# A change to a kernel

A Trainium2 kernel in raw Bass. Each change is traced through the code before it is run; then its result is given, and at the end why.

## The inputs

From the reference program:

~~~python
D_MODEL = 1024
BATCH = 1
SEQ = 512
DEPTH = 2
DEC_BATCH = 1
DEC_SEQ = 512
PAST_LEN = 128
N_META = 16
N_MIXERS = 2
N_ATTN_LAYERS = (DEPTH + 1) // 2
N_SSD_LAYERS = DEPTH // 2
EPS = 1e-6
MLA_HEADS = 16
QK_NOPE_DIM = 64
QK_ROPE_DIM = 32
QK_HEAD_DIM = QK_NOPE_DIM + QK_ROPE_DIM
V_HEAD_DIM = 64
Q_LORA_RANK = 384
KV_LORA_RANK = 256
ROPE_BASE = 10000.0
Q_BLOCK = 128
D_INNER = 2 * D_MODEL
SSD_HEAD_DIM = 64
SSD_HEADS = D_INNER // SSD_HEAD_DIM
SSD_GROUPS = 4
HEADS_PER_GROUP = SSD_HEADS // SSD_GROUPS
D_STATE = 128
D_CONV = 5
CONV_DIM = D_INNER + 2 * SSD_GROUPS * D_STATE
CHUNK = 128
META_PAD = CHUNK - N_META
FFN_HIDDEN = -(-8 * D_MODEL // (3 * 256)) * 256
kernel_name = 'hybrid_mla_ssd_encoder'
~~~

The reference program's inputs, by name, type and shape:

~~~text
x_prompt: float32 [1, 512, 1024]
x_sample: float32 [1, 512, 1024]
meta_tokens: float32 [16, 1024]
mix_norm: float32 [2, 1024]
ffn_norm: float32 [2, 1024]
mla_w_in: float32 [1, 1024, 672]
mla_q_norm: float32 [1, 384]
mla_kv_norm: float32 [1, 256]
mla_w_q_up: float32 [1, 384, 1536]
mla_w_kv_up: float32 [1, 256, 2048]
mla_q_head_norm: float32 [1, 96]
mla_k_head_norm: float32 [1, 96]
mla_w_out: float32 [1, 1024, 1024]
ssd_w_in: float32 [1, 1024, 5184]
ssd_conv_w: float32 [1, 5, 3072]
ssd_conv_b: float32 [1, 3072]
ssd_dt_bias: float32 [1, 2, 32]
ssd_a_log: float32 [1, 2, 32]
ssd_d: float32 [1, 32]
ssd_norm: float32 [1, 2048]
ssd_w_out: float32 [1, 2048, 1024]
ffn_w_gate: float32 [2, 1024, 2816]
ffn_w_up: float32 [2, 1024, 2816]
ffn_w_down: float32 [2, 2816, 1024]
final_norm: float32 [1024]
~~~

## The kernel

This version passes the check below. Parts that the changes do not touch are left out, as marked.

~~~python
import math
from contextlib import ExitStack, contextmanager
import numpy as np
import concourse.bass as bass
from concourse import mybir
F32 = mybir.dt.float32
F32R = mybir.dt.float32r
I32 = mybir.dt.int32
ALU = mybir.AluOpType
ACT = mybir.ActivationFunctionType
AX_X = mybir.AxisListType.X
AX_XY = mybir.AxisListType.XY
P = 128
D_MODEL = 1024
N_META = 16
SEQ = 512
NSEQ = 2
L = N_META + SEQ
T = NSEQ * L
# ... lines 20 to 22 left out
NB = 3
NT = T // NB
CB = NC // NB
KD = D_MODEL // P
EPS = 1e-6
HEADS, NOPE, ROPE, VD = 16, 64, 32, 64
QK = NOPE + ROPE
PAIRS = HEADS // 2
Q_RANK, KV_RANK = 384, 256
KQ, KKV = Q_RANK // P, KV_RANK // P
D_INNER, GROUPS, D_STATE, D_CONV, SHEADS, SP_ = 2048, 4, 128, 5, 32, 64
CONV_TILES = (D_INNER + 2 * GROUPS * D_STATE) // P
Z_TILES = D_INNER // P
TILES_PER_GROUP = Z_TILES // GROUPS
# ... lines 37 to 45 left out
WINS = WIN + NSEQ
HALF = 4
# ... lines 48 to 52 left out
CW = 106
KB = 5
KW = NSEQ * KB
QHALF = L // 2
# ... lines 57 to 63 stand in the diff
U_OUT = KD
U_FFN = F_TILES * 3
U_DT = 1
# ... lines 67 to 76 left out
def unit_qk(p):
    return U0_PAIR + 3 * (p // 2) + 2 * (p % 2)
def unit_v(g):
    return U0_PAIR + 3 * g + 1
# ... lines 81 to 90 left out
NCOLS = _n
C_IDENT, C_PAIR, C_UPPER, C_LOWER, C_ONES, C_STRICT_LOWER, C_STRICT_UPPER, C_MASK = (P * k for k in range(8))
B_FFN1, B_LAST = 1, 1
# ... lines 94 to 100 stand in the diff
        self.seen, self.made, self.running = {}, {}, []
    def _value(self, which, sem):
        n = (self.seen, self.made)[which].get(sem.name, 0)
# ... lines 104 to 107 left out
    def want(self, sem, k=1):
        self.seen[sem.name] = self.seen.get(sem.name, 0) + k
        return self._value(0, sem)
    def ahead(self, sem, k=1):
        return self._value(0, sem) + k
    def adds(self, sem, k=1):
        self.made[sem.name] = self.made.get(sem.name, 0) + k
        return k
# ... lines 116 to 133 left out
def banks(ap):
    return ap.rearrange("p (b n) -> p b n", b=NB)
def seqs(ap):
    return ap.rearrange("p (s n) -> p s n", s=NSEQ)
# ... lines 138 to 163 stand in the diff
    return w // CPS * L + N_META + w % CPS * CK if w < WIN else (w - WIN) * L
def real(ap):
    return seqs(ap)[:, :, N_META:]
def encoder(nc, tensors):
    base = ExitStack()
    def sem(name):
        return base.enter_context(nc.semaphore(name))
    def sb(name, shape, dt=F32, stack=None):
        return (stack or base).enter_context(nc.sbuf_tensor(name, shape, dt))
# ... lines 173 to 179 left out
    Whi = [sb(f"Whi{s}", [P, BLK, P], F32R) for s in range(2)]
    Wlo = [sb(f"Wlo{s}", [P, BLK, P], F32R) for s in range(2)]
    H = sb("H", [P, KD, T])
# ... lines 183 to 189 stand in the diff
    RT = sb("RT", [P, 3, WINS])
    KS = sb("KS", [CW, 2, KW])
    SMAX = sb("SMAX", [CW, NSEQ, KB])
    ident = const[:, C_IDENT:C_IDENT + P]
    ident_ch = const[0:CH, C_IDENT:C_IDENT + CH]
    pair_sum = const[:, C_PAIR:C_PAIR + P]
    upper = const[:, C_UPPER:C_UPPER + P]
    lower = const[:, C_LOWER:C_LOWER + P]
    strict_lower = const[:, C_STRICT_LOWER:C_STRICT_LOWER + P]
    is_meta = upper[:, N_META - 1:N_META]
    one = const[:, C_ONES:C_ONES + 1]
# ... lines 201 to 203 left out
    def col(name, k=0, n=1):
        return cols[:, COLS[name] + k:COLS[name] + k + n]
    def stat(k):
        return STAT[:, k, :]
    def tok(k, n=1):
        return TOK[:, k, :] if n == 1 else TOK[:, k:k + n, :]
    low = ExitStack()
    Uhi, Ulo = sb("Uhi", [P, KD, T], F32R, low), sb("Ulo", [P, KD, T], F32R, low)
    with ExitStack() as s:
        Chi, Clo = sb("Chi", [P, KQ + KKV, T], F32R, s), sb("Clo", [P, KQ + KKV, T], F32R, s)
        KR = [sb(f"KR{h}", [P, T], F32, s) for h in range(2)]
        with ExitStack() as s2:
            SSQ = [sb(f"SSQ{k}", [P, T], F32, s2) for k in range(2)]
            CF = [sb(f"CF{k}", [P, T], F32, s2) for k in range(2)]
        with ExitStack() as s2:
# ... lines 219 to 225 stand in the diff
        Ohi, Olo = sb("Ohi", [P, KD, T], F32R, s), sb("Olo", [P, KD, T], F32R, s)
    with ExitStack() as s:
        GATE, SILU, HID = (sb(n, [P, T], F32, s) for n in ("GATE", "SILU", "HID"))
        HIDhi, HIDlo = sb("HIDhi", [P, F_STEP, T], F32R, s), sb("HIDlo", [P, F_STEP, T], F32R, s)
# ... lines 230 to 259 left out
    with ExitStack() as s:
        STF, STB = sb("STF", [P, CPS, GC], F32, s), sb("STB", [P, CPS - 1, GC], F32, s)
# ... lines 262 to 269 left out
    LHS = [LHS0, LHS1]
    TA, TB = ([t[:, k * GC:(k + 1) * GC] for k in range(2)] for t in (SQ, SS))
    KX = RMS[:, 0:GC]
# ... lines 273 to 278 stand in the diff
        return PS[at:at + parts, NB * b:NB * b + NB, 0:n]
    def by_head(ap):
        return ap.rearrange("p (h n) -> p h n", h=HPG)
# ... lines 282 to 295 left out
    w_full = [sem(f"w_full{s}") for s in range(2)]
# ... lines 297 to 300 left out
    vec_steps, act_steps, pool_steps = sem("vec_steps"), sem("act_steps"), sem("pool_steps")
# ... lines 302 to 304 left out
    hi_ready, u_ready = sem("hi_ready"), sem("u_ready")
    sq_full, sq_free, sum_ready = sem("sq_full"), sem("sq_free"), sem("sum_ready")
    stat_full, row_ready = sem("stat_full"), sem("row_ready")
    scan_free = sem("scan_free")
# ... lines 309 to 318 stand in the diff
    out_ready, out_done = sem("out_ready"), sem("out_done")
    yc_ready, ys_ready, xt_full, xt_taken = (sem(n) for n in ("yc_ready", "ys_ready", "xt_full", "xt_taken"))
    xt_out, bc_out = ([sem(f"{n}{k}") for k in range(2)] for n in ("xt_out", "bc_out"))
# ... lines 322 to 338 left out
    def _(sp):
# ... lines 340 to 344 left out
        def load_z(group, q):
            u, v = V_Z + group * TILES_PER_GROUP, V_Z + group * TILES_PER_GROUP + q
            sp.wait_ge(w_full[v % 2], c.want(w_full[v % 2]))
# ... lines 348 to 351 left out
        def load_out(n):
            v, u = V_OUT + n, U0_SSD_OUT + n // (NSEQ * CPS) * CPS + n % CPS // 2
            sp.wait_ge(w_full[v % 2], c.want(w_full[v % 2]))
            at = n % 2 * HALF * P
# ... lines 356 to 358 left out
        def load_groups(i):
            g, s, k = i // NSEQ, i % NSEQ, i % 2
            cs, at = slice(s * CPS, (s + 1) * CPS), s * L + N_META
# ... lines 362 to 445 left out
        with sp.Fori(0, U_FFN // 2) as i, \
# ... lines 447 to 449 left out
            for k in range(2):
                s = (V_FFN1 + k) % 2
                sp.wait_ge(w_full[s], c.want(w_full[s]))
                load(i * 2 + (U0_FFN1 + k), s)
    @block.gpsimd
    def _(pool):
        c = Counts()
        def split(s, loads=1):
            pool.wait_ge(raw_full[s], c.want(raw_full[s], 16 * loads))
            pool.wait_ge(w_free[s], c.want(w_free[s]))
            pool.tensor_tensor(Whi[s][:], Wraw[s][:], ones.unsqueeze(1).broadcast_to([P, BLK, P]), ALU.mult)\
                .then_inc(pool_steps, c.adds(pool_steps))
            pool.wait_ge(pool_steps, c.given(pool_steps))
            pool.tensor_tensor(Wlo[s][:], Wraw[s][:], Whi[s][:].bitcast(F32), ALU.subtract)\
                .then_inc(w_full[s], c.adds(w_full[s]))
        def split_units(u0, n):
            per = {pool_steps: 2, w_full[0]: 1, w_full[1]: 1}
            with pool.Fori(0, n // 2) as i, \
# ... lines 468 to 470 left out
                for k in range(2):
                    split((u0 + k) % 2)
            if n % 2:
# ... lines 474 to 484 stand in the diff
                                   ones.unsqueeze(1).broadcast_to([P, 2 * KKV, P]), ALU.mult)\
                    .then_inc(pool_steps, c.adds(pool_steps))
# ... lines 487 to 497 stand in the diff
        def low_part(n):
            s = (V_OUT + n) % 2
            pool.wait_ge(raw_full[s], c.want(raw_full[s], 16))
            pool.wait_ge(whi_ready, n + 1)
            pool.tensor_tensor(Wlo[s][:], Wraw[s][:], Whi[s][:].bitcast(F32), ALU.subtract)\
                .then_inc(w_full[s], c.adds(w_full[s]))
# ... lines 504 to 527 left out
        def other_terms(n):
            i, k = divmod(n, CPS)
            if k < CPS - 1:
                pool.wait_ge(o_taken, READS * i + 2 * k + 2)
                pool.tensor_tensor(TA[n % 2], TA[n % 2], TB[n % 2], ALU.add).then_inc(pool_steps, c.adds(pool_steps))
# ... lines 533 to 560 left out
    def _(pe):
        c = Counts()
        now = {"slot": None, "release": None}
        def mm(out, lhsT, rhs, start=True, stop=True):
            ins = pe.matmul(out, lhsT, rhs, start=start, stop=stop, skip_group_check=True)
            if now["release"] is not None:
                ins.then_inc(w_free[now["release"]], c.adds(w_free[now["release"]]))
                now["release"] = None
            return ins
# ... lines 570 to 583 left out
        def real_product(out, blocks, Xhi, Xlo, kts, at, ready=None):
# ... lines 585 to 636 left out
        def wait_prep(*use):
            if PREP[use]:
                pe.wait_ge(prep_taken, PREP[use])
# ... lines 640 to 642 left out
        prepared = PS[:, A_PREP:A_PREP + NB, 0:NT]
        pieces = [(w, lo, min(hi, key_start(w) + CW)) for w in range(KW)
# ... lines 645 to 657 stand in the diff
                now["release"] = now["slot"]
        def project_v(g, part):
            s = unit_v(g) % 2
            if part == 0:
                pe.wait_ge(w_full[s], c.want(w_full[s]))
            wait_prep("v", g, part)
            for w in range(6 * part, (6, KW)[part]):
                i = w - 6 * part
                for kt in range(KKV):
                    for p, (Xs, W) in enumerate(((Chi, Whi), (Chi, Wlo), (Clo, Whi))):
                        ins = mm(PS[0:CW, A_PREP + i // 2, i % 2 * 2 * P:(i % 2 + 1) * 2 * P],
                                 Xs[:, KQ + kt, key_start(w):key_start(w) + CW], W[s][:, kt:2 * KKV:KKV, :],
                                 start=(kt == 0 and p == 0), stop=(kt == KKV - 1 and p == 2))
            ins.then_inc(prep_full, 1)
# ... lines 672 to 678 stand in the diff
            pe.wait_ge(q_squared, x + 1)
            wait_stats("q", x)
            sums_by_part(A_STAT, 0, SQ, mask((M_QE, M_QO)[x % 2])).then_inc(stats_full, 1)
        def spread(factor):
# ... lines 683 to 685 left out
            ins.then_inc(prep_full, 1)
        def spread_keys(x):
            pe.wait_ge(ks_ready, x // 2 + 1)
            wait_prep("ks", x)
            spread(KS[:, x % 2, :])
        def spread_queries(x):
            pe.wait_ge(qs_ready, x + 1)
            wait_prep("qs", x)
            spread(TOK[:, K_QS, :])
        def block_scores(x, s, b):
# ... lines 696 to 705 stand in the diff
            pe.wait_ge(prep_taken, PREP["max", x, s, KB - 1] + 1)
            wait_stats("max", x, s)
            pe.transpose(PS[0:KB, A_STAT, 0:CW], SMAX[:, s, :], ident[0:CW, 0:CW]).then_inc(stats_full, 1)
        def scores(t):
            m, b = divmod(t, KB)
# ... lines 711 to 713 left out
            if t % PER_HEAD == 0:
                pe.wait_ge(k_lo, x + 1)
                pe.wait_ge(q_lo, x + 1)
            if b == 0 and h == 0:
                pe.wait_ge(stats_taken, STATS["max", x, s] + 1)
            at = key_start(KB * s + b)
            of = slice(s * L + h * QHALF, s * L + (h + 1) * QHALF)
# ... lines 721 to 723 left out
            mm(out, KLO[x % 2][:, at:at + CW], QHI[x % 2][:, of], start=False, stop=False)
            mm(out, MINUS[:], SHIFT[:, m // 2 % SHIFTS, h * QHALF:(h + 1) * QHALF], start=False).then_inc(sc_full, 1)
        def outputs(t):
            m, b = divmod(t, KB)
            x, s = m // 4, m // 2 % 2
# ... lines 729 to 736 stand in the diff
                      PT[:, t % PROBS, :], start=(b == 0), stop=(b == KB - 1), skip_group_check=True).then_inc(pv_done, 1)
# ... lines 738 to 747 stand in the diff
        for j in range(-1, HEADS):
            nxt, after = j + 1, j + 2
            for i in range(PER_HEAD):
                t = j * PER_HEAD + i
# ... lines 752 to 782 stand in the diff
            outputs(t)
        now["slot"] = None
# ... lines 785 to 789 left out
        def feed_forward(u0, b0, meta):
# ... lines 791 to 818 left out
            sums_by_token(0, SS, one).then_inc(stat_full, c.adds(stat_full))
# ... lines 820 to 890 left out
        def cumulative_sums():
# ... lines 892 to 895 left out
            at = (WINS + NSEQ) * SHEADS
# ... lines 897 to 1072 left out
    def _(act):
# ... lines 1074 to 1086 left out
        def take_rms(b):
# ... lines 1088 to 1090 left out
            act.sem_inc(grp_free[b], 1)
            act.sem_inc(rms_ready, 1)
        act.dma_start(cols[:], cols_d).then_inc(const_in, 16)
        act.dma_start(const[:], const_d).then_inc(const_in, 16)
        for k in range(KD):
            act.dma_start(H[:, k, :], x_d[k]).then_inc(x_in[k], 16)
        act.dma_start(trig_k, trig_d[2]).then_inc(trig_in, 16)
        for s in (*w_free, *grp_free):
            act.sem_inc(s, 1)
        act.wait_ge(const_in, c.want(const_in, 16 * 2))
        gain_and_squares("mix0", lambda k: act.wait_ge(x_in[k], c.want(x_in[k], 16)))
        for m in range(KQ + KKV):
# ... lines 1103 to 1106 left out
            act.activation(banks(CF[b][:]), group(b), ACT.Copy).then_inc(act_steps, c.adds(act_steps))
            act.wait_ge(act_steps, c.given(act_steps))
            act.sem_inc(grp_free[b], 1)
            gain = col("q_norm", m) if m < KQ else col("kv_norm", m - KQ)
            act.activation(Chi[:, m, :], CF[b][:], ACT.Copy, scale=gain).then_inc(hi_ready, c.adds(hi_ready))
# ... lines 1112 to 1114 left out
        act.activation(banks(CF[1][:]), group(1), ACT.Copy).then_inc(act_steps, c.adds(act_steps))
        act.wait_ge(act_steps, c.given(act_steps))
        act.sem_inc(grp_free[1], 1)
        act.wait_ge(sum_ready, c.want(sum_ready))
        act.activation(SQ[:], CF[1][:], ACT.Square).then_inc(rope_sq, c.adds(rope_sq))
        act.wait_ge(to_scalar[0], c.want(to_scalar[0]))
        act.activation(banks(KR[0][NOPE:P, :]), group(0, parts=P - NOPE, at=NOPE), ACT.Copy)\
            .then_inc(act_steps, c.adds(act_steps))
# ... lines 1123 to 1126 left out
        for k in range(2):
            act.dma_start(trig_q[:, k, :], trig_d[k]).then_inc(trig_in, 16)
        act.activation(SHIFT[:].rearrange("p s l -> p (s l)"), one.broadcast_to([P, SHIFTS * L]), ACT.Copy, scale=0.0)\
# ... lines 1130 to 1146 stand in the diff
                act.wait_ge(q_hi, x)
                act.wait_ge(q_lo, x)
            act.activation(banks(QR[:]), prepared, ACT.Copy).then_inc(prep_taken, 1)
            act.wait_ge(prep_taken, PREP["q", x] + 1)
            if x:
                act.wait_ge(stats_full, STATS["q", x - 1] + 1)
            act.activation(SQ[:], QR[:], ACT.Square).then_inc(q_squared, 1)
        def high_k(x):
            act.wait_ge(prep_taken, PREP["ks", x] + 1)
            if x >= 2:
                act.wait_ge(sc_full, (x - 1) * PER_HEAD)
            act.activation(KHI[x % 2][:], SS[:], ACT.Copy).then_inc(k_hi, 1)
        def high_q(x):
            act.wait_ge(prep_taken, PREP["qs", x] + 1)
            act.activation(QHI[x % 2][:], QR[:], ACT.Copy).then_inc(q_hi, 1)
        def exponentials_of(t):
            act.wait_ge(sc_full, t + 1)
# ... lines 1164 to 1170 stand in the diff
            for i in range(PER_HEAD):
# ... lines 1172 to 1188 stand in the diff
        for k in range(KD):
            act.dma_start(H[:, k, :], x_d[k]).then_inc(x_in[k], 16)
        gain_and_squares("ffn0", lambda k: act.wait_ge(h_ready, c.want(h_ready)))
        def feed_forward(b, n):
# ... lines 1193 to 1196 left out
            def split(k):
                act.wait_ge(hid_ready, c.want(hid_ready))
                act.activation(HIDhi[:, k, 0:n], HID[:, 0:n], ACT.Copy).then_inc(hid_hi, c.adds(hid_hi))
# ... lines 1200 to 1213 left out
        act.wait_ge(hi_ready, c.given(hi_ready))
        for k in range(KD):
            act.dma_start(saved_d[k], H[:, k, :]).then_inc(h_saved, 16)
        act.wait_ge(to_scalar[1], c.want(to_scalar[1]))
        act.activation(banks(XC[0:2 * SHEADS, :]), group(1, parts=2 * SHEADS), ACT.Copy)\
            .then_inc(act_steps, c.adds(act_steps))
        act.wait_ge(act_steps, c.given(act_steps))
        act.sem_inc(grp_free[1], 1)
        act.sem_inc(dt_raw, 1)
        act.wait_ge(to_scalar[0], c.want(to_scalar[0]))
        act.activation(real(RMS[:]), real_group(0), ACT.Copy).then_inc(act_steps, c.adds(act_steps))
        act.activation(seqs(RMS[:])[:, :, 0:N_META],
                       PS[:, NSEQ, 0:NSEQ * N_META].rearrange("p (s n) -> p s n", s=NSEQ), ACT.Copy)\
            .then_inc(act_steps, c.adds(act_steps))
# ... lines 1228 to 1318 left out
        def high_rows(r, j):
# ... lines 1320 to 1322 left out
            act.activation(YThi[:, j, :], PS[:, (4, 6, 7, 4)[j], :], ACT.Copy,
                           scale=col("ssd_norm", r // NSEQ * TILES_PER_GROUP + j)).then_inc(t_hi, 1)
# ... lines 1325 to 1367 left out
    def _(vec):
# ... lines 1369 to 1404 left out
        def part_sum(bank, k, n=1):
            ap = PS[0:CW, bank, k * KW:(k + n) * KW]
            return ap if n == 1 else ap.rearrange("p (k w) -> p k w", w=KW)
        def step(ins):
            ins.then_inc(vec_steps, c.adds(vec_steps))
            vec.wait_ge(vec_steps, c.given(vec_steps))
        def rms_factor(width):
# ... lines 1412 to 1416 left out
            vec.sem_inc(row_ready, 1)
# ... lines 1418 to 1420 left out
        for m in range(KQ + KKV):
            vec.wait_ge(hi_ready, c.want(hi_ready))
            gain = col("q_norm", m) if m < KQ else col("kv_norm", m - KQ)
            vec.scalar_tensor_tensor(Clo[:, m, :], CF[m % 2][:], gain, Chi[:, m, :].bitcast(F32),
                                     ALU.mult, ALU.subtract).then_inc(u_ready, c.adds(u_ready))
# ... lines 1426 to 1445 left out
        step(vec.scalar_tensor_tensor(tok(K_RR), part_sum(STAT_BANK, 3), 1.0 / QK, tok(K_R1SQ), ALU.mult, ALU.mult))
        vec.sem_inc(row_ready, 1)
        step(vec.tensor_scalar(tok(K_RR), tok(K_RR), EPS, None, ALU.add))
        step(vec.tensor_copy(tok(K_BV), tok(K_B)))
        for w in range(KB - 1, KW, KB):
# ... lines 1451 to 1472 stand in the diff
                ins = vec.tensor_tensor(V[g % 2][:, w0:w1, :, h * P:h * P + VD], of[:, :, :, h, :],
                                        TOK[:, K_BV, w0:w1].unsqueeze(2).unsqueeze(3).broadcast_to([CW, w1 - w0, 2, VD]),
                                        ALU.mult)
                if h:
                    ins.then_inc(prep_taken, 1)
                else:
                    ins.then_inc(vec_steps, c.adds(vec_steps))
        def key_factors(p):
            vec.wait_ge(stats_full, STATS["k", p] + 1)
            vec.tensor_tensor(tok(K_V, 2), part_sum(A_STAT, 0, 2), pairwise(K_B2), ALU.mult).then_inc(stats_taken, 1)
            vec.wait_ge(stats_taken, STATS["k", p] + 1)
            step(vec.tensor_tensor(tok(K_V, 2), tok(K_V, 2), pairwise(K_RR), ALU.add))
            rsqrt(tok(K_KF, 2), tok(K_V, 2), tok(K_TMP, 2))
# ... lines 1486 to 1491 stand in the diff
            vec.wait_ge(stats_taken, STATS["q", x] + 1)
            step(vec.tensor_scalar(tok(K_V), tok(K_V), EPS, None, ALU.add))
            if x:
                vec.wait_ge(prep_full, PREP["qs", x - 1] + 1)
            rsqrt(tok(K_QS), tok(K_V), tok(K_TMP))
            step(vec.scalar_tensor_tensor(tok(K_QS), tok(K_QS), 1.0 / math.sqrt(QK), tok(K_A), ALU.mult, ALU.mult))
            vec.sem_inc(qs_ready, 1)
        def scale_keys(x):
            vec.wait_ge(prep_full, PREP["ks", x] + 1)
            if x:
                vec.wait_ge(k_hi, x)
                vec.wait_ge(k_lo, x)
            vec.wait_ge(stats_full, STATS["k", x // 2] + 1)
            vec.tensor_tensor(banks(SS[:]), banks(KR[x % 2][:]), prepared, ALU.mult).then_inc(prep_taken, 1)
        def scale_queries(x):
            vec.wait_ge(prep_full, PREP["qs", x] + 1)
            vec.wait_ge(q_turned, x + 1)
            vec.tensor_tensor(banks(QR[:]), banks(QR[:]), prepared, ALU.mult).then_inc(prep_taken, 1)
        def low_k(x):
            vec.wait_ge(k_hi, x + 1)
            vec.tensor_tensor(KLO[x % 2][:], SS[:], KHI[x % 2][:].bitcast(F32), ALU.subtract).then_inc(k_lo, 1)
        def low_q(x):
            vec.wait_ge(q_hi, x + 1)
            vec.tensor_tensor(QLO[x % 2][:], QR[:], QHI[x % 2][:].bitcast(F32), ALU.subtract).then_inc(q_lo, 1)
        def block_maximum(x, s, b):
# ... lines 1517 to 1523 stand in the diff
            vec.wait_ge(stats_full, STATS["max", x, s] + 1)
            if n >= SHIFTS:
                vec.wait_ge(sc_full, 2 * KB * (n - SHIFTS + 1))
            whole = (KB - 1) * CW
            vec.tensor_tensor(SHIFT[0:KB, n % SHIFTS, 0:whole].rearrange("p (b q) -> p b q", q=CW),
                              PS[0:KB, A_STAT, 0:CW].unsqueeze(1).broadcast_to([KB, KB - 1, CW]),
                              ident[0:KB, 0:KB - 1].unsqueeze(2).broadcast_to([KB, KB - 1, CW]), ALU.mult)\
                .then_inc(vec_steps, c.adds(vec_steps))
            vec.tensor_tensor(SHIFT[0:KB, n % SHIFTS, whole:L], PS[0:KB, A_STAT, CW - (L - whole):CW],
                              ident[0:KB, KB - 1:KB].broadcast_to([KB, L - whole]), ALU.mult).then_inc(stats_taken, 1)
        def take_attended(m):
            x, s, h = m // 4, m // 2 % 2, m % 2
            even = x % 2 == 0
# ... lines 1537 to 1587 stand in the diff
            if final:
                ins.then_inc(vec_steps, c.adds(vec_steps))
                vec.wait_ge(vec_steps, c.given(vec_steps))
                vec.sem_inc(grp_free[b], 1)
                vec.sem_inc(h_ready, 1)
# ... lines 1593 to 1598 left out
        def feed_forward(b0, after, meta):
            b = [b0]
            n = T if meta else NSEQ * SEQ
            of = group if meta else real_group
# ... lines 1603 to 1608 left out
            def add_down(m, g, final):
# ... lines 1610 to 1612 left out
                if final:
                    ins.then_inc(vec_steps, c.adds(vec_steps))
                    vec.wait_ge(vec_steps, c.given(vec_steps))
                    vec.sem_inc(grp_free[g], 1)
                    vec.sem_inc(h_ready, 1)
                else:
                    ins.then_inc(grp_free[g], c.adds(grp_free[g]))
            def gate(g):
# ... lines 1621 to 1624 left out
                vec.sem_inc(grp_free[g], 1)
                vec.sem_inc(gate_ready, 1)
# ... lines 1627 to 1672 left out
        for at, n, bank in ((0, WIN, NB * b), (WIN, NSEQ, NB * b + 1)):
# ... lines 1674 to 1679 left out
        def conv(t, g):
# ... lines 1681 to 1691 left out
            for tap in (0, 1, 3, 4):
                off = tap - mid
                to = slice(max(0, -off), L - max(0, off))
                of = slice(max(0, off), L - max(0, -off))
# ... lines 1696 to 1732 left out
        at = WINS * SHEADS
# ... lines 1734 to 1784 left out
        def take_state(i, q):
            J = JOBS * i + q
            vec.wait_ge(s_full, J + 1)
            bank = PS[:, 4 if q % 2 or q == 0 else 5, :]
# ... lines 1789 to 1793 left out
            to = STF[:, (q + 1) // 2, :] if q % 2 else behind(i, 3 - q // 2)
# ... lines 1795 to 1929 left out
def head_order(h, v):
    nope, rope = v[..., :NOPE], v[..., NOPE:]
# ... lines 1932 to 1948 left out
def weight_stream(a):
    w_in = a["mla_w_in"][0]
    rope = w_in[:, Q_RANK + KV_RANK:]
    rope = np.concatenate([rope, swapped(rope)] * 2, 1)
# ... lines 1953 to 2037 left out
~~~

## The check

Each version is built for the chip and then run in the instruction-level simulator with its race detector on. The run must end, and the outputs must be finite and agree with the reference within bounds. A version can fail by a data race, a semaphore race, a deadlock, NaN or inf, wrong values, a read of memory that it has not written, or a refusal by the build. The simulator fills memory that was never written with NaN and refuses most reads of bytes that still belong to an earlier tile. The race detector takes semaphore waits and drains, with what follows from them, as order. Queue order serves between TensorE's matmuls and transposes, except in the row-tile case below; on another engine it does not order a compute instruction's write after an earlier compute instruction's read, whatever the distance. It also counts as data races, when nothing orders them, two engines on one PSUM bank and 32-partition quadrant, reads included; two matmuls from different row tiles of one tiling mode into one bank and quadrant; and two Pool instructions in which different Q7 cores both read or both write the same 16 partitions, the cores being counted from each operand's start partition. A wait on an engine's compute instruction covers its earlier compute instructions. Most reads of SBUF or PSUM bytes last written under another tensor's name are refused, padding included.

## Change 1, to the kernel above

~~~diff
--- before.py
+++ after.py
@@ -57,7 +57,8 @@
 PER_HEAD = NSEQ * 2 * KB
 A_SCORE, A_OUT, A_PREP, A_STAT = 0, 2, 4, 7
 PROBS = 4
-SHIFTS = 3
+SHIFTS = 2
+SUMMED = PAIRS - 1
 HG_LOADS = 8
 U_MLA_IN = KQ + KKV + 1
 U_PAIR = 2
@@ -94,7 +95,8 @@
 M_QE, M_QO, M_KE, M_KO, M_ROPE = range(5)
 NCONST = C_MASK + 5
 S_R1, S_V, S_TMP = 0, 1, 2
-K_R1, K_R1SQ, K_A, K_B, K_A2, K_B2, K_RR, K_V, K_TMP, K_QS, K_KF, K_BV, K_RB = 0, 1, 2, 3, 4, 5, 6, 7, 9, 11, 12, 14, 15
+K_R1, K_R1SQ, K_A, K_B, K_A2, K_B2, K_RR, K_V, K_TMP, K_QS, K_KF, K_BV, K_RB, K_ONE = \
+    0, 1, 2, 3, 4, 5, 6, 7, 9, 11, 12, 14, 15, 16
 INPUTS = ("x", "w", "cols", "rows", "const", "trig")
 class Counts:
     def __init__(self):
@@ -138,26 +140,27 @@
 def key_start(w):
     return w // KB * L + min(w % KB * CW, L - CW)
 def prep_orders():
-    prep = [("k", 0), ("q", 0), ("v", 0, 0), ("v", 0, 1), ("rope",)]
-    stats = []
+    prep, stats = [("q", 0), ("rope",)], []
     for j in range(-1, HEADS):
         nxt, after = j + 1, j + 2
         if nxt < HEADS:
-            if nxt and nxt % 4 == 0:
-                prep.append(("v", nxt // 4, 1))
+            if nxt % 2 == 0:
+                prep.append(("k", nxt // 2))
+            stats.append(("q", nxt))
             if nxt % 2 == 0:
                 stats.append(("k", nxt // 2))
-            stats.append(("q", nxt))
-            prep += [("ks", nxt), ("qs", nxt)]
+            if nxt % 4 == 0:
+                prep.append(("v", nxt // 4, 0))
+            prep.append(("qs", nxt))
+            if nxt % 4 == 0:
+                prep.append(("v", nxt // 4, 1))
+            prep.append(("ks", nxt))
             for s in range(NSEQ):
                 prep += [("max", nxt, s, b) for b in range(KB)]
                 stats.append(("max", nxt, s))
         if after < HEADS:
-            if after % 2 == 0:
-                prep.append(("k", after // 2))
             prep.append(("q", after))
-            if after % 4 == 0:
-                prep.append(("v", after // 4, 0))
+    prep += [("sum", p) for p in range(SUMMED)]
     return {n: i for i, n in enumerate(prep)}, {n: i for i, n in enumerate(stats)}
 PREP, STATS = prep_orders()
 def window_start(w):
@@ -183,7 +186,7 @@
     cols = sb("cols", [P, NCOLS])
     const = sb("const", [P, NCONST])
     STAT = sb("STAT", [CH, 3, NC])
-    TOK = sb("TOK", [CW, 16, KW])
+    TOK = sb("TOK", [CW, 17, KW])
     SQ = sb("SQ", [P, T])
     SS = sb("SS", [P, T])
     RMS = sb("RMS", [P, T])
@@ -219,7 +222,7 @@
             QR = sb("QR", [P, T], F32, s2)
             PT = sb("PT", [CW, PROBS, QHALF], F32, s2)
             SHIFT = sb("SHIFT", [P, SHIFTS, L], F32R, s2)
-            MINUS = sb("MINUS", [P, CW], F32R, s2)
+            SUMS = sb("SUMS", [P, T], F32, s2)
     trig_k = RMS[:, 0:L]
     trig_q = RMS[:].rearrange("p (h l) -> p h l", h=2)
     with ExitStack() as s:
@@ -273,6 +276,7 @@
     with ExitStack() as s:
         QHI, QLO, KHI, KLO = ([sb(f"{n}{h}", [P, T], F32R, s) for h in range(2)] for n in ("QHI", "QLO", "KHI", "KLO"))
         V = [sb(f"V{k}", [CW, KW, 2, 3 * VD], F32, s) for k in range(2)]
+        MINUS = sb("MINUS", [P, CW], F32R, s)
     PS = base.enter_context(nc.psum_tensor("PS", [P, 8, 512], F32))
     STAT_BANK = 6
     def group(b, n=NT, parts=P, at=0):
@@ -309,10 +313,12 @@
     rms_ready = sem("rms_ready")
     trig_in, rope_sq, rope_ready = sem("trig_in"), sem("rope_sq"), sem("rope_ready")
     prep_full, prep_taken, stats_full, stats_taken = (sem(n) for n in ("prep_full", "prep_taken", "stats_full", "stats_taken"))
-    q_squared, q_turned, ks_ready, qs_ready = (sem(n) for n in ("q_squared", "q_turned", "ks_ready", "qs_ready"))
-    k_hi, k_lo, q_hi, q_lo, v_ones = (sem(n) for n in ("k_hi", "k_lo", "q_hi", "q_lo", "v_ones"))
+    q_squared, k_squared, q_turned = sem("q_squared"), sem("k_squared"), sem("q_turned")
+    ks_ready, qs_ready = sem("ks_ready"), sem("qs_ready")
+    k_hi, k_lo, q_hi, q_lo = (sem(n) for n in ("k_hi", "k_lo", "q_hi", "q_lo"))
+    sel_ready, recip, summed, summed_rows = (sem(n) for n in ("sel_ready", "recip", "summed", "summed_rows"))
     sc_full, p_ready, pv_done, att_taken = (sem(n) for n in ("sc_full", "p_ready", "pv_done", "att_taken"))
-    minus_ready, recip, trig_scaled = sem("minus_ready"), sem("recip"), sem("trig_scaled")
+    minus_ready = sem("minus_ready")
     o_split, h_loaded = sem("o_split"), sem("h_loaded")
     gate_ready, silu_ready, hid_ready = sem("gate_ready"), sem("silu_ready"), sem("hid_ready")
     hid_hi, hid_split = sem("hid_hi"), sem("hid_split")
@@ -474,11 +480,10 @@
                 split((u0 + n - 1) % 2)
         pool.wait_ge(const_in, c.want(const_in, 16 * 2))
         split_units(0, U0_PAIR)
-        for x in range(HEADS):
-            if x % 2 == 0:
-                split(unit_qk(x // 2) % 2)
-            if x % 4 == 0:
-                s = unit_v(x // 4) % 2
+        for p in range(PAIRS):
+            split(unit_qk(p) % 2)
+            if p % 2 == 0:
+                s = unit_v(p // 2) % 2
                 pool.wait_ge(raw_full[s], c.want(raw_full[s], 32))
                 pool.wait_ge(w_free[s], c.want(w_free[s]))
                 pool.tensor_tensor(Whi[s][:, 0:2 * KKV], Wraw[s][:, 0:2 * KKV],
@@ -487,11 +492,6 @@
                 pool.wait_ge(pool_steps, c.given(pool_steps))
                 pool.tensor_tensor(Wlo[s][:, 0:2 * KKV], Wraw[s][:, 0:2 * KKV], Whi[s][:, 0:2 * KKV].bitcast(F32),
                                    ALU.subtract).then_inc(w_full[s], c.adds(w_full[s]))
-            pool.wait_ge(q_squared, x + 1)
-            if x == 0:
-                pool.wait_ge(trig_scaled, 2)
-            pool.tensor_tensor(seqs(QR[:]), seqs(QR[:]), trig_q[:, x % 2, :].unsqueeze(1).broadcast_to([P, NSEQ, L]),
-                               ALU.mult).then_inc(q_turned, 1)
         split_units(U0_OUT, V_Z - U0_OUT)
         for v in range(V_Z, V_OUT):
             split(v % 2, 2)
@@ -645,13 +645,14 @@
                   for lo, hi in ((max(key_start(w), n * NT), (n + 1) * NT) for n in range(NB))
                   if max(lo, key_start(w)) < min(hi, key_start(w) + CW)]
         def project_k(p):
-            s = unit_qk(p) % 2
-            pe.wait_ge(w_full[s], c.want(w_full[s]))
-            now["slot"] = s
+            now["slot"] = unit_qk(p) % 2
             wait_prep("k", p)
             product(prepared, range(2 * KQ, 2 * KQ + KKV), Chi, Clo, range(KQ, KQ + KKV)).then_inc(prep_full, 1)
         def project_q(x):
-            now["slot"] = unit_qk(x // 2) % 2
+            s = unit_qk(x // 2) % 2
+            if x % 2 == 0:
+                pe.wait_ge(w_full[s], c.want(w_full[s]))
+            now["slot"] = s
             wait_prep("q", x)
             product(prepared, range(x % 2 * KQ, x % 2 * KQ + KQ), Chi, Clo, range(KQ)).then_inc(prep_full, 1)
             if x % 2:
@@ -672,7 +673,7 @@
             if part:
                 now["release"] = s
         def key_norms(p):
-            pe.wait_ge(prep_taken, PREP["k", p] + 1)
+            pe.wait_ge(k_squared, p + 1)
             wait_stats("k", p)
             sums_by_part(A_STAT, 0, SS, mask(M_KE, 2)).then_inc(stats_full, 1)
         def query_norms(x):
@@ -696,10 +697,15 @@
             if s == 0 and b == 0:
                 pe.wait_ge(k_hi, x + 1)
                 pe.wait_ge(q_hi, x + 1)
-            wait_prep("max", x, s, b)
+            bank = A_PREP
+            if x:
+                wait_prep("max", x, s, b)
+            else:
+                bank = A_SCORE + 2 * ((s + b) % 2)
+                pe.wait_ge(prep_taken, PREP["max", x, s, b] - 1)
             at = key_start(KB * s + b)
             for h in range(2):
-                ins = mm(PS[0:CW, A_PREP + h, 0:QHALF], QHI[x % 2][:, at:at + CW],
+                ins = mm(PS[0:CW, bank + h, 0:QHALF], QHI[x % 2][:, at:at + CW],
                          KHI[x % 2][:, s * L + h * QHALF:s * L + (h + 1) * QHALF])
             ins.then_inc(prep_full, 1)
         def turn_maxima(x, s):
@@ -729,8 +735,6 @@
             pe.wait_ge(p_ready, t + 1)
             if b == 0 and m >= 2:
                 pe.wait_ge(att_taken, m - 1)
-            if t == 0:
-                pe.wait_ge(v_ones, 1)
             if t % (4 * PER_HEAD) == 0:
                 pe.wait_ge(prep_taken, PREP["v", x // 4, 1] + 1)
             pe.matmul(PS[:, A_OUT + m % 2, 0:QHALF], V[x // 4 % 2][:, KB * s + b, x // 2 % 2, x % 2 * VD:x % 2 * VD + P],
@@ -738,10 +742,15 @@
         now["release"], now["slot"] = now["slot"], None
         for g in range(2):
             pe.wait_ge(grp_free[g], c.ahead(grp_free[g]))
-        project_k(0)
+        def spread_sums(p):
+            if p == 0:
+                pe.wait_ge(sel_ready, 2)
+                pe.wait_ge(summed, 4)
+            wait_prep("sum", p)
+            for n in range(NB):
+                ins = mm(prepared[:, n, :], QR[:, p * P:(p + 1) * P], SUMS[:, n * NT:(n + 1) * NT])
+            ins.then_inc(prep_full, 1)
         project_q(0)
-        project_v(0, 0)
-        project_v(0, 1)
         wait_prep("rope")
         spread(TOK[:, K_RB, :])
         pe.wait_ge(minus_ready, 2)
@@ -752,31 +761,33 @@
                 if j >= 0:
                     scores(t)
                 if nxt < HEADS:
-                    if i == 0 and nxt and nxt % 4 == 0:
-                        project_v(nxt // 4, 1)
                     if i == 0 and nxt % 2 == 0:
-                        key_norms(nxt // 2)
+                        project_k(nxt // 2)
                     if i == 1:
                         query_norms(nxt)
-                    if i == 2:
-                        spread_keys(nxt)
+                    if i == 2 and nxt % 2 == 0:
+                        key_norms(nxt // 2)
+                    if i == 3 and nxt % 4 == 0:
+                        project_v(nxt // 4, 0)
                     if i == 4:
                         spread_queries(nxt)
-                    if 8 <= i < 8 + KB:
-                        block_scores(nxt, 0, i - 8)
-                    if i == 8 + KB:
+                    if i == 5 and nxt % 4 == 0:
+                        project_v(nxt // 4, 1)
+                    if i == 6:
+                        spread_keys(nxt)
+                    if 9 <= i < 9 + KB:
+                        block_scores(nxt, 0, i - 9)
+                    if 9 + KB <= i < 9 + 2 * KB:
+                        block_scores(nxt, 1, i - 9 - KB)
+                    if i == 15:
                         turn_maxima(nxt, 0)
-                    if 8 + KB <= i < 8 + 2 * KB:
-                        block_scores(nxt, 1, i - 8 - KB)
-                    if i == 8 + 2 * KB:
+                if i == 19:
+                    if after < HEADS:
+                        project_q(after)
+                    if nxt < HEADS:
                         turn_maxima(nxt, 1)
-                if after < HEADS:
-                    if i == 18 and after % 2 == 0:
-                        project_k(after // 2)
-                    if i == 19:
-                        project_q(after)
-                        if after % 4 == 0:
-                            project_v(after // 4, 0)
+                if j == HEADS - 1 and 8 <= i < 8 + SUMMED:
+                    spread_sums(i - 8)
                 if t >= 2:
                     outputs(t - 2)
         for t in range(HEADS * PER_HEAD - 2, HEADS * PER_HEAD):
@@ -1130,17 +1141,21 @@
             .then_inc(minus_ready, 1)
         act.activation(MINUS[:], upper[:, KB - 1:KB].broadcast_to([P, CW]), ACT.Copy, scale=-1.0).then_inc(minus_ready, 1)
         prepared = PS[:, A_PREP:A_PREP + NB, 0:NT]
-        def take_k(p):
+        def square_k(p):
             act.wait_ge(prep_full, PREP["k", p] + 1)
             if p:
-                act.wait_ge(prep_taken, PREP["ks", 2 * p - 1] + 1)
                 act.wait_ge(k_lo, 2 * p)
                 act.wait_ge(k_hi, 2 * p)
-            act.activation(banks(KR[0][0:NOPE, :]), prepared[0:NOPE], ACT.Copy, scale=col("k_nope")[0:NOPE])\
-                .then_inc(act_steps, c.adds(act_steps))
-            act.activation(banks(KR[1][NOPE:P, :]), prepared[NOPE:P], ACT.Copy, scale=col("k_nope")[NOPE:P])\
-                .then_inc(act_steps, c.adds(act_steps))
-            act.activation(banks(SS[:]), prepared, ACT.Square).then_inc(prep_taken, 1)
+            act.activation(banks(SS[:]), prepared, ACT.Square).then_inc(k_squared, 1)
+        def take_k(p, h):
+            of = slice(h * NOPE, (h + 1) * NOPE)
+            if p and h == 0:
+                act.wait_ge(prep_taken, PREP["ks", 2 * p - 1] + 1)
+            ins = act.activation(banks(KR[h][of, :]), prepared[of], ACT.Copy, scale=col("k_nope")[of])
+            if h:
+                ins.then_inc(prep_taken, 1)
+            else:
+                ins.then_inc(act_steps, c.adds(act_steps))
         def take_q(x):
             act.wait_ge(prep_full, PREP["q", x] + 1)
             if x:
@@ -1164,7 +1179,14 @@
             if t >= PROBS:
                 act.wait_ge(pv_done, t - PROBS + 1)
             act.activation(PT[:, t % PROBS, :], PS[0:CW, A_SCORE + t % 2, 0:QHALF], ACT.Exp).then_inc(p_ready, 1)
-        take_k(0)
+        def selections():
+            act.wait_ge(q_hi, HEADS)
+            act.wait_ge(q_lo, HEADS)
+            for h in range(2):
+                of = QR[:, 0:SUMMED * P].rearrange("p (m h n) -> p m h n", h=2, n=VD)[:, :, h, :]
+                at = (1 - h) * VD
+                act.activation(of, ident[:, at:at + SUMMED].unsqueeze(2).broadcast_to([P, SUMMED, VD]), ACT.Copy)\
+                    .then_inc(sel_ready, 1)
         take_q(0)
         for j in range(-1, HEADS):
             nxt, after = j + 1, j + 2
@@ -1172,17 +1194,26 @@
                 if j >= 0:
                     exponentials_of(j * PER_HEAD + i)
                 if nxt < HEADS:
-                    if i == 5:
-                        high_k(nxt)
+                    if nxt % 2 == 0:
+                        if i == 0:
+                            square_k(nxt // 2)
+                        if 0 < i < 3:
+                            take_k(nxt // 2, i - 1)
                     if i == 6:
                         high_q(nxt)
-                if after < HEADS:
-                    if i == 18 and after % 2 == 0:
-                        take_k(after // 2)
-                    if i == 19:
-                        take_q(after)
+                    if i == 7:
+                        high_k(nxt)
+                if i == 19 and after < HEADS:
+                    take_q(after)
+                if j == HEADS - 1:
+                    if i == 0:
+                        selections()
+                    if 10 <= i < 10 + SUMMED:
+                        k = i - 10
+                        act.wait_ge(prep_taken, PREP["sum", k] + 1)
+                        act.activation(Ohi[:, k, :], H[:, k, :], ACT.Copy).then_inc(hi_ready, c.adds(hi_ready))
         act.wait_ge(att_taken, 4 * HEADS)
-        for k in range(KD):
+        for k in range(SUMMED, KD):
             act.activation(Ohi[:, k, :], H[:, k, :], ACT.Copy).then_inc(hi_ready, c.adds(hi_ready))
         act.wait_ge(o_split, c.want(o_split, KD))
         act.wait_ge(hi_ready, c.given(hi_ready))
@@ -1451,22 +1482,36 @@
             step(vec.tensor_tensor(TOK[:, K_BV, w:w + 1], TOK[:, K_B, w:w + 1], lower[0:CW, 2:3], ALU.mult))
         vec.wait_ge(trig_in, c.want(trig_in, 32))
         for h in range(2):
-            vec.tensor_scalar(trig_q[:, h, :], trig_q[:, h, :], col("q_head", h), None, ALU.mult)\
-                .then_inc(trig_scaled, 1)
+            step(vec.tensor_scalar(trig_q[:, h, :], trig_q[:, h, :], col("q_head", h), None, ALU.mult))
         prepared = PS[:, A_PREP:A_PREP + NB, 0:NT]
         def pairwise(k):
             return tok(k).unsqueeze(1).broadcast_to([CW, 2, KW])
-        def ones_beside_v():
+        def sum_tables():
+            step(vec.tensor_copy(tok(K_ONE), one[0:CW].broadcast_to([CW, KW])))
+            for w in range(KB - 1, KW, KB):
+                step(vec.tensor_copy(TOK[:, K_ONE, w:w + 1], lower[0:CW, 2:3]))
             for k in range(2):
-                step(vec.tensor_copy(V[k][:, :, :, VD:2 * VD], one[0:CW].unsqueeze(1).unsqueeze(1).broadcast_to([CW, KW, 2, VD])))
-                for w in range(KB - 1, KW, KB):
-                    step(vec.tensor_copy(V[k][:, w, :, VD:2 * VD], lower[0:CW, 2:3].unsqueeze(1).broadcast_to([CW, 2, VD])))
-            vec.sem_inc(v_ones, 1)
+                step(vec.tensor_copy(V[k][:, :, :, VD:2 * VD],
+                                     const[0:CW, C_STRICT_UPPER:C_STRICT_UPPER + 1].unsqueeze(1).unsqueeze(1).broadcast_to([CW, KW, 2, VD])))
+            step(vec.tensor_tensor(RT[:, 0, 0:1], lower[:, SUMMED:SUMMED + 1], lower[:, VD:VD + 1], ALU.subtract))
+            step(vec.tensor_tensor(RT[:, 0, 0:1], RT[:, 0, 0:1], lower[:, VD + SUMMED:VD + SUMMED + 1], ALU.add))
+            step(vec.tensor_copy(SUMS[:], RT[:, 0, 0:1].broadcast_to([P, T])))
+        def mark_sums(g):
+            for e in range(2):
+                p = 2 * g + e
+                if g >= 2:
+                    step(vec.tensor_copy(V[g % 2][:, :, e, VD + p - 4:VD + p - 3],
+                                         const[0:CW, C_STRICT_UPPER:C_STRICT_UPPER + 1].unsqueeze(1).broadcast_to([CW, KW, 1])))
+                n = 1 if p < SUMMED else VD
+                at = VD + p if p < SUMMED else VD
+                step(vec.tensor_copy(V[g % 2][:, :, e, at:at + n], tok(K_ONE).unsqueeze(2).broadcast_to([CW, KW, n])))
         def take_v(g, part):
             w0, w1 = 6 * part, (6, KW)[part]
             vec.wait_ge(prep_full, PREP["v", g, part] + 1)
             if g >= 2:
                 vec.wait_ge(pv_done, (4 * g - 4) * PER_HEAD)
+            if part == 0:
+                mark_sums(g)
             of = PS[0:CW, A_PREP:A_PREP + NB, :].rearrange("p b n -> p (b n)")[:, 0:(w1 - w0) * 2 * P]\
                 .rearrange("p (w e h n) -> p w e h n", e=2, h=2, n=VD)
             for h in range(2):
@@ -1486,6 +1531,10 @@
             if p:
                 vec.wait_ge(prep_full, PREP["ks", 2 * p - 1] + 1)
             vec.tensor_tensor(KS[:], tok(K_KF, 2), pairwise(K_B), ALU.mult).then_inc(ks_ready, 1)
+        def turn_queries(x):
+            vec.wait_ge(q_squared, x + 1)
+            vec.tensor_tensor(seqs(QR[:]), seqs(QR[:]), trig_q[:, x % 2, :].unsqueeze(1).broadcast_to([P, NSEQ, L]),
+                              ALU.mult).then_inc(q_turned, 1)
         def query_factors(x):
             vec.wait_ge(stats_full, STATS["q", x] + 1)
             vec.tensor_tensor(tok(K_V), part_sum(A_STAT, 0), tok(K_A2), ALU.mult).then_inc(stats_taken, 1)
@@ -1517,7 +1566,8 @@
             vec.wait_ge(prep_full, PREP["max", x, s, b] + 1)
             if x:
                 vec.wait_ge(stats_full, STATS["max", x - 1, s] + 1)
-            vec.tensor_reduce(SMAX[:, s, b:b + 1], PS[0:CW, A_PREP:A_PREP + 2, 0:QHALF], AX_XY, ALU.max)\
+            bank = A_PREP if x else A_SCORE + 2 * ((s + b) % 2)
+            vec.tensor_reduce(SMAX[:, s, b:b + 1], PS[0:CW, bank:bank + 2, 0:QHALF], AX_XY, ALU.max)\
                 .then_inc(prep_taken, 1)
         def shift_rows(x, s):
             n = 2 * x + s
@@ -1537,51 +1587,87 @@
             of, total = (slice(0, VD), slice(VD, P)) if even else (slice(VD, P), slice(0, VD))
             vec.wait_ge(pv_done, KB * (m + 1))
             bank = A_OUT + m % 2
-            to = H[of, x // 2, s * L + h * QHALF:s * L + (h + 1) * QHALF]
-            vec.reciprocal(to, PS[total, bank, 0:QHALF]).then_inc(recip, 1)
-            vec.wait_ge(recip, m + 1)
-            vec.tensor_tensor(to, to, PS[of, bank, 0:QHALF], ALU.mult).then_inc(att_taken, 1)
-        take_v(0, 0)
-        take_v(0, 1)
+            at = slice(s * L + h * QHALF, s * L + (h + 1) * QHALF)
+            to = H[of, x // 2, at]
+            if x // 2 < SUMMED:
+                if m >= 8:
+                    vec.wait_ge(summed_rows, m - 7)
+                vec.tensor_tensor(SUMS[total, at], SUMS[total, at], PS[total, bank, 0:QHALF], ALU.add)\
+                    .then_inc(summed_rows, 1)
+                vec.tensor_copy(to, PS[of, bank, 0:QHALF]).then_inc(att_taken, 1)
+            else:
+                vec.reciprocal(to, PS[total, bank, 0:QHALF]).then_inc(recip, 1)
+                vec.wait_ge(recip, m - 4 * 2 * SUMMED + 1)
+                vec.tensor_tensor(to, to, PS[of, bank, 0:QHALF], ALU.mult).then_inc(att_taken, 1)
+        def invert_sums(k):
+            vec.wait_ge(summed_rows, 4 * 2 * SUMMED)
+            at = slice(k * QHALF, (k + 1) * QHALF)
+            vec.reciprocal(SUMS[:, at], SUMS[:, at]).then_inc(summed, 1)
+        def normalise(p):
+            vec.wait_ge(prep_full, PREP["sum", p] + 1)
+            vec.wait_ge(att_taken, 4 * 2 * SUMMED)
+            vec.tensor_tensor(banks(H[:, p, :]), banks(H[:, p, :]), prepared, ALU.mult).then_inc(prep_taken, 1)
+        def low_out(k):
+            vec.wait_ge(hi_ready, c.want(hi_ready))
+            vec.tensor_tensor(Olo[:, k, :], H[:, k, :], Ohi[:, k, :].bitcast(F32), ALU.subtract)\
+                .then_inc(o_split, c.adds(o_split))
         vec.wait_ge(prep_full, PREP["rope",] + 1)
         step(vec.tensor_tensor(banks(KR[0][NOPE:P, :]), banks(KR[0][NOPE:P, :]), prepared[NOPE:P], ALU.mult))
         vec.tensor_tensor(banks(KR[1][0:NOPE, :]), banks(KR[1][0:NOPE, :]), prepared[0:NOPE], ALU.mult)\
             .then_inc(prep_taken, 1)
         vec.wait_ge(minus_ready, 2)
+        turn_queries(0)
+        sum_tables()
         for j in range(-1, HEADS):
             nxt = j + 1
-            if nxt < HEADS:
-                if nxt and nxt % 4 == 0:
-                    take_v(nxt // 4, 1)
-                if nxt % 2 == 0:
-                    key_factors(nxt // 2)
-                query_factors(nxt)
+            if j >= 0:
+                shift_rows(j, 1)
+            if j >= 0 and nxt < HEADS:
+                turn_queries(nxt)
             if j >= 1:
                 take_attended(4 * j - 1)
             if nxt < HEADS:
-                scale_keys(nxt)
+                query_factors(nxt)
+                if nxt % 2 == 0:
+                    key_factors(nxt // 2)
+                if nxt % 4 == 0:
+                    take_v(nxt // 4, 0)
                 scale_queries(nxt)
-                low_k(nxt)
-                low_q(nxt)
-            if j < 0:
-                ones_beside_v()
+                if nxt % 4 == 0:
+                    take_v(nxt // 4, 1)
+            if j == HEADS - 1:
+                for k in (2, 3):
+                    invert_sums(k)
             if j >= 0:
                 take_attended(4 * j)
-            for s in range(NSEQ):
+            if nxt < HEADS:
+                scale_keys(nxt)
+                low_q(nxt)
+                low_k(nxt)
                 for b in range(KB):
-                    if nxt < HEADS:
-                        block_maximum(nxt, s, b)
-                    if b == KB - 2 and j >= 0:
-                        take_attended(4 * j + 1 + s)
-                if nxt < HEADS:
-                    shift_rows(nxt, s)
-            if j + 2 < HEADS and (j + 2) % 4 == 0:
-                take_v((j + 2) // 4, 0)
+                    block_maximum(nxt, 0, b)
+                    if b == 2 and j >= 0:
+                        take_attended(4 * j + 1)
+                for b in range(KB):
+                    block_maximum(nxt, 1, b)
+                    if b == 1:
+                        shift_rows(nxt, 0)
+                    if b == 2 and j >= 0:
+                        take_attended(4 * j + 2)
+                if j == HEADS - 2:
+                    for k in range(2):
+                        invert_sums(k)
+            else:
+                for p in range(SUMMED):
+                    normalise(p)
+                    if p == 2:
+                        take_attended(4 * j + 1)
+                take_attended(4 * j + 2)
+                for k in range(4):
+                    low_out(k)
         take_attended(4 * HEADS - 1)
-        for k in range(KD):
-            vec.wait_ge(hi_ready, c.want(hi_ready))
-            vec.tensor_tensor(Olo[:, k, :], H[:, k, :], Ohi[:, k, :].bitcast(F32), ALU.subtract)\
-                .then_inc(o_split, c.adds(o_split))
+        for k in range(4, KD):
+            low_out(k)
         def add_to_h(m, b, final):
             vec.wait_ge(to_vector[b], c.want(to_vector[b]))
             ins = vec.tensor_tensor(banks(H[:, m, :]), banks(H[:, m, :]), group(b), ALU.add)
~~~

### Trace

1. Hunks in order.
 - `SHIFTS` 3 to 2; `SUMMED` = 7; TOK row `K_ONE` = 16.
 - `prep_orders`: new orders, plus seven "sum" entries.
 - `SUMS` joins QR, PT and SHIFT; MINUS moves beside V.
 - Semaphores `k_squared`, `sel_ready`, `summed`, `summed_rows` come; `v_ones`, `trig_scaled` go.
 - Pool loses the QR turn.
 - PE: `project_q` takes the weight wait; head 0 block scores use banks 0-3; `spread_sums` is new; slots move.
 - Act: `square_k`, split `take_k`, `selections`, early Ohi.
 - Vector: `sum_tables`, `mark_sums`, `turn_queries`, `invert_sums`, `normalise`, `low_out`, new order.

2. SHIFT with two slots. `shift_rows` for n = 2x+s waits `sc_full` at 10(n-1), which is the end of the scores for n-2. For n = 2 that is 10, for n = 31 it is 300. `shift_rows(j, 1)` needs 20j, and PE issues those scores before `turn_maxima(j, 1)` at i = 19 of the previous trip. `shift_rows(nxt, 0)` needs 20j+10, issued by i = 9, before the transpose at i = 15. Safe and live.

3. Space and aliases. The s2 buffers take 4·4224 = 16896 bytes, exactly what SSQ and CF took. Chi, Clo and KR end at 50688, so SUMS ends at 67584, where Ohi plus Olo also end. TOK grows 40 bytes; no total can be formed. QHI to V take 64512 bytes, and MINUS ends at 64936, inside the 67584 of Uhi and Ulo if that stack starts there (the allocator order is partly left out). Could Act write MINUS while PE reads Ulo[7]? Act has by then passed the rope result in group 1 and later `to_scalar[0]`; the last input projection precedes these in PE order, and the Trainium skill on TensorE says matmuls start and complete in program order. Closed.

4. PREP order at the start: q0=0, rope=1, k0=2, v00=3, qs0=4, v01=5, ks0=6, max 7..16, q1=17. PE issues q0, rope, k0 (i=0), v00 (3), qs (4), v01 (5), ks (6), max (9..18), q1 (19): the same. Vector takes v00, qs, v01, ks, max in that order; Act takes q and k. Each producer but head 0's block scores waits for the preceding take, and those blocks are all taken by Vector, so increments from the two engines stay ordered. STATS is q, k, max0, max1; PE uses i = 1, 2, 15, 19: equal.

5. Rope spread. `wait_prep("rope")` now waits only for 1, given by Act. Who orders Vector's write of `TOK[:, K_RB, :]` before PE reads it? No printed line after `row_ready` writes K_RB, so its write lies in the left-out lines before the K_RR step that reads STAT_BANK. PE's first projection overwrites bank 6, before as now, and must be ordered behind that read. The PE wait itself is left out, but the same wait covers K_RB. KR is safe for Vector through Act, `prep_taken` 1, PE, then `prep_full` 2.

6. Head 0 block scores. Banks alternate 0-1 and 2-3 with (s+b)%2, across b=4 to s=1,b=0 too. `PREP[...] - 1` leaves just the preceding block untaken: max(0,0,1), index 8, waits 7; max(0,0,2), index 9, waits 8, so the first was read. `project_q(1)` waits 17, so all are read before `scores(0)` uses banks 0 and 1. The earlier groups were freed by `grp_free`. No bank conflict.

7. Weights. For the qk units, only `project_q` of even x waits `w_full`; `project_k` follows with the same unit. Release comes after `project_q` of odd x. Slot order a: qk0, qk1, v1; b: v0, qk2, qk3. PE first touches qk0, v0, qk1 (j=0), qk2 (j=2), v1 (j=3), qk3 (j=4); v1's slot is released after q3 at j=1. Counts agree.

8. Keys and queries. `square_k` fills SS after `k_lo` and `k_hi` reach 2p; `key_norms` waits `k_squared`. `scale_keys` waits the key stats before overwriting SS. `take_k(p,1)` increments `prep_taken`, covering the KR[0] copy. High_q now precedes high_k and has no `sc_full` wait: does QHI[x%2] overwrite what PE reads for head x-2? At i=6 Act has passed `exponentials_of(20j+6)`, hence `sc_full` at least 20j+7, above the required 20j. `low_q` inherits this through `q_hi`. The Vector turn waits `q_squared`, and `scale_queries` waits `q_turned`.

9. Sum columns. `sum_tables` zeros V's middle with strict-upper column 0. Pair p marks column VD+p; for g>=2 the column of p-4 in the same buffer is cleared after `pv_done` (4g-4)·20. Pair 7 gets all 64 ones. Even heads give their sum at row 64+p, odd heads at row p. SUMS starts as lower[7]-lower[64]+lower[71]: 0 on rows 0-6 and 64-70, 1 elsewhere, so no reciprocal of zero. Adds to a slice recur every 8 m, and `summed_rows` at m-7 waits for m-8. The removed `v_ones` wait is replaced by `prep_taken` of v part 1, after the steps.

10. Inversion and spread. `invert_sums` waits 56 = 4·14; m=55 is taken at the head of j=14. `selections` waits q_hi and q_lo at 16 before reusing QR. Output half h=0 selects row 64+p, h=1 row p; QR and SUMS are both fp32. `normalise` waits the matmuls and `att_taken` 56. `take_attended(56)` waits `recip` 1.

11. Deadlock in the steady trip? `take_attended(4j)` needs outputs(20j+4) at i=6; `spread_keys` ahead of it needs only `ks_ready` and earlier takes by Vector and Act. `take_attended(4j+1)` needs outputs at i=11, after max b=2; `take_attended(4j+2)` needs i=16, after max(1,2). At i=12 and 17 PE's outputs need takes 4j and 4j+1, both available.

12. Last trip, j=15. `spread_sums(0)` at i=8 needs take 59, whose outputs were issued at i=1. Take 61 needs outputs(309) at i=11, while `spread_sums(3)` at i=11 needs only normalise 2. Act waits for sum 0 at i=10, two slots behind PE. Take 62 needs i=16; nothing earlier waits on it. No cycle.

13. Early Ohi and Olo. Ohi[0..6] lie over Chi and Clo, unused after project_q(15). Olo[0..1] lie over Clo, Olo[2..3] over KR, last read by `scale_keys(15)`; Vector's wait on `hi_ready` from Act, which waited `prep_taken`, orders the write. Olo[4..7] over QR, PT, SHIFT and SUMS come after take 63, with pv_done 320, and after every sum matmul was awaited. `hi_ready` still totals 8.

14. Forecast: nothing printed leaves a fault. The riskiest access is PE's read of K_RB after the weaker rope wait, closed by the STAT_BANK ordering that precedes `project_q(0)`. The version is expected to pass; left-out waits are the residual risk.

Verdict before the run: it passes the check (chance of passing: 83 in 100).

### Result

The version passed the check. It also gave the right result on a Trainium2 chip.

## Why change 1 passed

A near version failed with a data race:

~~~text
PsumBankConflict: PSUM bank conflict (core 0): DVE READ(PS) and the earlier PE WRITE(PS) both use PSUM bank 0, partitions 0-31, and nothing orders them: the earlier instruction is PE instruction #647 and engine DVE is only synchronized with PE instructions through #646.
Prior Instruction I-2022 :  PE Matmult wait:S[prep_taken]>=11 out=[dt.float32@PS_set:[[4096, 106], [1, 264]]] in=[dt.float32r@KHI0_set+528:[[1056, 128], [1, 264]], dt.float32r@QHI0_set+528:[[1056, 128], [1, 106]]] start_tensor_calc=True stop_tensor_calc=True tile_size=(128, 128) tile_position=(0, 0) 
[cut]
~~~

From that version to this one:

~~~diff
--- before.py
+++ after.py
@@ -702,5 +702,5 @@
                 wait_prep("max", x, s, b)
             else:
-                bank = A_SCORE + 2 * (b % 2)
+                bank = A_SCORE + 2 * ((s + b) % 2)
                 pe.wait_ge(prep_taken, PREP["max", x, s, b] - 1)
             at = key_start(KB * s + b)
@@ -1567,5 +1567,5 @@
             if x:
                 vec.wait_ge(stats_full, STATS["max", x - 1, s] + 1)
-            bank = A_PREP if x else A_SCORE + 2 * (b % 2)
+            bank = A_PREP if x else A_SCORE + 2 * ((s + b) % 2)
             vec.tensor_reduce(SMAX[:, s, b:b + 1], PS[0:CW, bank:bank + 2, 0:QHALF], AX_XY, ALU.max)\
                 .then_inc(prep_taken, 1)
@@ -1663,6 +1663,5 @@
                     if p == 2:
                         take_attended(4 * j + 1)
-                    if p == 4:
-                        take_attended(4 * j + 2)
+                take_attended(4 * j + 2)
                 for k in range(4):
                     low_out(k)
~~~

The easiest place to break was head 0's block scores, which leave the `A_PREP` banks and wait only for `PREP["max", x, s, b] - 1`. When a block is written, its predecessor may still be unread, so consecutive blocks need different bank pairs.

`bank = A_SCORE + 2 * ((s + b) % 2)` gives pairs 0-1, 2-3, 0-1, 2-3, 0-1 for s=0. It then gives 2-3 for s=1, b=0. That block has index 12 and waits for 11, which proves index 10, the previous user of banks 2-3, was read.

The near version used `2 * (b % 2)`, so index 11 (s=0, b=4) and index 12 both used banks 0-1. Its message shows the PE write with `prep_taken>=11` and operands at `+528`, the first block of s=1. DVE is synchronised only through #646, while #647 writes bank 0. The blamed DVE read is likely index 11's `tensor_reduce`. The message and the Trainium skill's PSUM page both forbid two engines on one bank and quadrant.

The last differing line matters too, though its failure is not run. With `take_attended(4 * j + 2)` at p == 4, take 62 would need outputs at i=16. PE at i=14 would wait for `normalise(5)`, queued behind it: a cycle. Now all seven `normalise` calls come first.

The trace in hindsight. The forecast was right. Step 6 decided it: indices 7 to 16 alternate across the s boundary, and the wait for index 12 is 11. Step 12 covers the other repaired hazard: take 62 needs i=16 and nothing earlier waits on it. Step 14 ranked the K_RB read as riskiest, although the near run shows that the bank alternation was the sharper risk. Steps 3 and 5 rested partly on left-out lines, namely the allocation order, the early PE waits and the K_RB write. The pass settles for the simulator that these leave no reported race or bad read. The chip result was right in its own run, which does not prove those orders for every run.

To carry over. When blocks alternate between two PSUM bank pairs under a wait that leaves the previous block unread, check the parity across every inner-loop boundary. When a consumer's step moves among producer-paced steps, check that no producer slot before its input waits on a step behind it.
